# A change to a kernel

A Trainium2 kernel in Tile. Each change is traced through the code before it is run; then its result is given, and at the end why.

## The inputs

From the reference program:

~~~python
D_MODEL = 1024
BATCH = 1
SEQ = 512
DEPTH = 1
DEC_BATCH = 8
DEC_SEQ = 4
PAST_LEN = 512
PAGE_SIZE = 128
D_MIX = D_MODEL
H_ATT = 4
ATT_DQ = 64
ATT_KDIM = 2 * ATT_DQ
ATT_DV = D_MIX // 2 // H_ATT
H_ML = 4
ML_DH = D_MIX // 2 // H_ML
FFN_DIM = 2816
NUM_BUCKETS = 32
MAX_DISTANCE = 128
Q_BLOCK = 128
MLSTM_CHUNK = 64
EPS = 1e-6
D_IN = H_ATT * (2 * ATT_KDIM + ATT_DV) + 4 * H_ML * ML_DH + 2 * H_ML
kernel_name = 'hymba_diffattn_mlstm_macaron_step'
_drawn_inputs = setup_inputs
def setup_inputs(seed: int = 0) -> dict:
    key = jax.random.key(seed)
    ks = jax.random.split(key, 24)
    n_pages = PAST_LEN // PAGE_SIZE
    n_used = DEC_BATCH * n_pages
    n_phys = n_used + n_used // 4
    def nrm(k, shape, s):
        return jax.random.normal(k, shape, jnp.float32) * s
    x_prompt = nrm(ks[0], (BATCH, SEQ, D_MODEL), 1.0)
    x_sample = nrm(ks[1], (DEC_BATCH, DEC_SEQ, D_MODEL), 1.0)
    cache_k = nrm(ks[2], (DEPTH, n_phys, PAGE_SIZE, H_ATT, ATT_KDIM), 1.0)
    cache_v = nrm(ks[3], (DEPTH, n_phys, PAGE_SIZE, H_ATT, ATT_DV), 1.0)
    state_C = nrm(ks[4], (DEPTH, DEC_BATCH, H_ML, ML_DH, ML_DH), 0.1)
    state_n = nrm(ks[5], (DEPTH, DEC_BATCH, H_ML, ML_DH), 0.1)
    state_m = nrm(ks[6], (DEPTH, DEC_BATCH, H_ML), 1.0)
    page_table = jax.random.permutation(ks[7], n_phys)[:n_used].reshape(DEC_BATCH, n_pages).astype(jnp.int32)
    rel_bias = nrm(ks[8], (NUM_BUCKETS, H_ATT), 0.5)
    norm_gains = 1.0 + nrm(ks[9], (DEPTH, 6, D_MODEL), 0.05)
    ffn_w_gate = nrm(ks[10], (DEPTH, 2, D_MODEL, FFN_DIM), D_MODEL ** -0.5)
    ffn_w_up = nrm(ks[11], (DEPTH, 2, D_MODEL, FFN_DIM), D_MODEL ** -0.5)
    ffn_w_down = nrm(ks[12], (DEPTH, 2, FFN_DIM, D_MODEL), FFN_DIM ** -0.5)
    w_in = nrm(ks[13], (DEPTH, D_MODEL, D_IN), D_MODEL ** -0.5)
    b_i = nrm(ks[14], (DEPTH, 1, H_ML), 0.1)
    b_f = jnp.linspace(3.0, 6.0, H_ML, dtype=jnp.float32)[None, None, :] + nrm(ks[15], (DEPTH, 1, H_ML), 0.1)
    b_gates = jnp.concatenate([b_i, b_f], axis=1)
    lam_q = nrm(ks[16], (DEPTH, 2, ATT_DQ), 0.1)
    lam_k = nrm(ks[17], (DEPTH, 2, ATT_DQ), 0.1)
    attn_norm = 1.0 + nrm(ks[18], (DEPTH, ATT_DV), 0.05)
    mlstm_norm = 1.0 + nrm(ks[19], (DEPTH, ML_DH), 0.05)
    w_out = nrm(ks[20], (DEPTH, D_MIX, D_MODEL), D_MIX ** -0.5)
    return {'x_prompt': x_prompt, 'x_sample': x_sample, 'cache_k': cache_k, 'cache_v': cache_v,
            'state_C': state_C, 'state_n': state_n, 'state_m': state_m, 'page_table': page_table,
            'rel_bias': rel_bias, 'norm_gains': norm_gains, 'ffn_w_gate': ffn_w_gate, 'ffn_w_up': ffn_w_up,
            'ffn_w_down': ffn_w_down, 'w_in': w_in, 'b_gates': b_gates, 'lam_q': lam_q, 'lam_k': lam_k,
            'attn_norm': attn_norm, 'mlstm_norm': mlstm_norm, 'w_out': w_out}
def setup_inputs(seed=0):
    import zlib
    import numpy as np
    out = dict(_drawn_inputs(seed))
    spreads = {}
    factors = {'lam_q': 8.0, 'lam_k': 15.978, 'mlstm_norm': 2.971, 'attn_norm': 3.76}
    for name, (base, spread) in spreads.items():
        noise = np.random.default_rng([zlib.crc32(name.encode()), seed]).standard_normal(out[name].shape)
        drawn = base * np.exp(spread * noise) if base else spread * noise
        out[name] = __import__('jax').numpy.asarray(drawn.astype(out[name].dtype))
    for name, factor in factors.items():
        out[name] = (out[name] * factor).astype(out[name].dtype)
    return out
~~~

## The kernel

This version passes the check below. Parts that the changes do not touch are left out, as marked.

~~~python
import math
from contextlib import ExitStack
import numpy as np
import concourse.bass as bass
import concourse.tile as tile
from concourse import mybir
from concourse.bass import IndirectOffsetOnAxis
F32 = mybir.dt.float32
F32R = mybir.dt.float32r
I32 = mybir.dt.int32
AF = mybir.ActivationFunctionType
ALU = mybir.AluOpType
AX = mybir.AxisListType
PSUM = bass.MemoryType.PSUM
D = 1024
SEQ = 512
NB = 8
# ... lines 18 to 26 stand in the diff
H = 4
DH = 128
DQ = 64
FFN = 2816
KT = D // 128
KF = FFN // 128
# ... lines 33 to 46 stand in the diff
         "t15 h13 d13 m21 t16 h14 d14 m21 t17 h15 d15 m21 h16 d16 m21 h17 d17 m21 s01")
NQ = 2
AHEAD = 3
NBK = 32
MAXD = 128
# ... lines 52 to 63 left out
        self.cols = {}
        self.parts = []
# ... lines 66 to 68 left out
        self.cols[name] = (self.w, a.shape[0], a.shape[1])
# ... lines 70 to 142 left out
def _take(gen, n):
    for _ in range(n):
        next(gen)
def _run(*gens):
    while gens:
        gens = [g for g in gens if next(g, StopIteration) is not StopIteration]
class _Halves:
    def __init__(self, *tiles):
        self.tiles = tiles
    def __getitem__(self, key):
        p, k, *c = key
        if isinstance(k, slice):
            a, b = k.indices(KT)[:2]
            assert a // WK == (b - 1) // WK
            k, i = slice(a % WK, a % WK + b - a), a // WK
        else:
            k, i = k % WK, k // WK
        return self.tiles[i][(p, k, *c)]
class _Builder:
# ... lines 162 to 166 left out
        self.ctx = ctx
        self.cb, self.cm, self.cs = _constants()
    def cols(self, half):
        return slice(0, HA) if half == 0 else slice(HA, T)
    def hw(self, half):
        return HA if half == 0 else HB
    def load_raw(self, src, cols):
        nk = src.shape[1]
        t = self.raw.tile([128, 8, 256], F32, name="raw")
        self.nc.sync.dma_start(out=t[:, 0:nk, 0:cols], in_=src)
        return t
    def split(self, raw, nk, c0, pool=None, step=WK, into=None, r0=0):
        wh, wl = into or self.w_tiles(pool)
        w = []
        for k0 in range(0, nk, step):
            n = min(step, nk - k0)
            r = slice(r0 + k0, r0 + k0 + n)
            self.parts(raw[:, k0:k0 + n, c0:c0 + 128], wh[:, r], wl[:, r])
            w += [(wh[:, k, :], wl[:, k, :]) for k in range(r.start, r.stop)]
        return w
    def parts(self, src, high, low):
        self.nc.scalar.copy(out=high, in_=src)
        self.nc.vector.tensor_tensor(out=low, in0=src, in1=high.bitcast(F32), op=ALU.subtract)
    def w_tiles(self, pool=None):
        return [(pool or self.wt).tile([128, KT, 128], F32R, name=name) for name in ("wh", "wl")]
    def mm3(self, ps, w, xh, xl, k0, first, last):
        nc = self.nc
        for k, (wh, wl) in enumerate(w):
            st = first and k == 0
            sp = k0 + k == last - 1
            nc.tensor.matmul(ps, lhsT=wh, rhs=xh(k0 + k), start=st, stop=False)
            nc.tensor.matmul(ps, lhsT=wh, rhs=xl(k0 + k), start=False, stop=False)
            self.last_mm = nc.tensor.matmul(ps, lhsT=wl, rhs=xh(k0 + k), start=False, stop=sp).ins
            yield
# ... lines 201 to 203 left out
    def acc_tile(self, half):
        return self.acc.tile([128, 512], F32, name="acc")[:, 0:self.hw(half)]
    def smp_tile(self, half):
        return self.smp.tile([128, 512], F32, name="smp")[:, 0:self.hw(half)]
    def ps_tile(self):
        return self.aux.tile([128, 512], F32, name="aux")
    def table(self):
        self.tc.keep_in_program_order(self.nc.scalar.preload_act_table_set("natural_log_exp_and_others"))
    def rstd_act(self, src, dim, out):
        nc = self.nc
        n = out.shape[0]
        nc.scalar.activation(out=out, in_=src, func=AF.Ln, scale=1.0 / dim, bias=self.eps[0:n, 0:1])
        nc.scalar.activation(out=out, in_=out, func=AF.Exp, scale=-0.5)
    def rstd(self, ss, n, out):
        ps = self.ps_tile()
        self.nc.tensor.matmul(ps[:, 0:n], lhsT=self.ones, rhs=ss, start=True, stop=True)
        self.rstd_act(ps[:, 0:n], D, out)
    def h_tiles(self, half, ffn=False):
# ... lines 222 to 224 left out
    def h_high(self, half, k, gi, hh, xk=None):
        xk = self.X[:, k, self.cols(half)] if xk is None else xk
        self.nc.scalar.activation(out=hh[:, k, :], in_=xk, func=AF.Copy, scale=self.gain[:, gi * KT + k:gi * KT + k + 1])
    def h_low(self, half, k, gi, hh, hl, xk=None):
# ... lines 229 to 231 left out
    def h_sums(self, hs, half):
# ... lines 233 to 235 left out
        for k in range(KT):
            sq = ss if k == 0 else self.tmp.tile([128, HA], F32, name="sq", bufs=3)[:, 0:n]
            nc.scalar.activation(out=sq, in_=self.X[:, k, self.cols(half)], func=AF.Square)
            if k:
                nc.vector.tensor_tensor(out=ss, in0=ss, in1=sq, op=ALU.add)
            yield
        hs[half] = (*hs[half][:2], ss, None)
    def rs(self, hs, half):
        hh, hl, ss, r = hs[half]
        if r is None:
            if hs[1 - half][3] is None:
                self.r = self.rp.tile([128, T], F32, name="r")
            r = self.r[:, self.cols(half)]
            self.rstd(ss, self.hw(half), r)
            hs[half] = (hh, hl, ss, r)
        return r
# ... lines 252 to 264 stand in the diff
        self.last_sq = sq
        if not (first or hold):
            nc.vector.tensor_tensor(out=ss, in0=ss, in1=sq, op=ALU.add)
        self.last_evac = nc.scalar.activation(out=self.yt[half][:, m, :], in_=ps, func=AF.Copy, scale=g).ins
    def bridge_rstd(self, half):
        r = self.tmp.tile([128, HA], F32, name="rpost", bufs=1)[:, 0:self.hw(half)]
        self.rstd(self.ssp[half], self.hw(half), r)
        return r
    def bridge(self, half, r, gi, hs):
        nc = self.nc
        yt = self.yt[half]
        n = self.hw(half)
        hh, hl = self.h_tiles(half, gi == 4)
# ... lines 278 to 290 left out
        hs[half] = (hh, hl)
        _run(self.h_sums(hs, half))
        yield
    def ffn_views(self, li):
        return [self.i[n][0, li].rearrange("(k p) m -> p k m", p=128)
                for n in ("ffn_w_gate", "ffn_w_up", "ffn_w_down")]
    def ffn_first(self, li, between=None, lead=None):
        raws = lead or [self.raw.tile([128, 8, 256], F32, name="raw") for _ in range(2)]
        for sub in range(2):
            cs = slice(sub * 128, sub * 128 + 128)
# ... lines 301 to 309 left out
    def ffn_weights(self, li, first=None, skip=0):
        wg, wu, _ = self.ffn_views(li)
        for mc in range(KF // 2):
            cs = slice(mc * 256, mc * 256 + 256)
# ... lines 314 to 317 left out
            for sub in range(2):
                for r in (rg, ru):
                    if skip:
                        skip -= 1
                    else:
                        yield self.split(r, KT, sub * 128, step=KT)
    def u_tiles(self, li, ctx):
        return ctx.enter_context(self.tc.tile_pool(name="u%d" % li, bufs=1))
    def right_parts(self, gi, place, pool):
        nc = self.nc
        n = place[:, 0:KT]
        def scaled(k0):
            for k in range(k0, k0 + WK):
                nc.vector.scalar_tensor_tensor(out=n[:, k, :], in0=self.X[:, k, :],
                                               scalar=self.minus[:, gi * KT + k:gi * KT + k + 1], in1=self.r,
                                               op0=ALU.mult, op1=ALU.mult)
# ... lines 334 to 425 stand in the diff
        for u in range(PLAIN, KF, 2):
# ... lines 427 to 432 stand in the diff
                if u == PLAIN:
                    next(making, None)
                    if p == 5:
                        loaded = raws(u + 2)
                if p == 5:
                    plus(s3, g0, u0)
                    plus(u0, u0, u1)
                elif p == 6:
                    plus(u0, u0, g0)
                elif p == 3:
                    plus(u0, u0, g1)
                src = {1: g0, 2: g1, 4: u1, 7: s3}.get(p, u0)
                w = [x.rearrange("p (k a) m -> p k (a m)", a=2) for x in self.w_tiles()]
                self.parts(src, *w)
                for r in range(2):
                    if p == 1:
                        a.append(self.acc.tile([128, 512], F32, name="acc")[:, 0:HALF])
# ... lines 450 to 456 stand in the diff
                        x = uu[:, r, C0]
                        plus(x, ps, p1[:, r])
                        nc.scalar.activation(out=x, in_=x, func=AF.Silu, scale=-1.0)
                    elif p == 7:
                        plus(uu[:, r, C1], ps, p5[:, r])
                    elif p == 3:
                        x = u2[:, r]
                        plus(x, ps, x)
                        nc.scalar.activation(out=x, in_=x, func=AF.Silu, scale=-1.0)
                    elif p == 4:
                        x = uu[:, r, C0]
                        nc.vector.tensor_tensor(out=x, in0=ps, in1=x, op=ALU.mult)
                    if u == PLAIN:
                        next(beside, None)
# ... lines 471 to 489 stand in the diff
                nc.vector.tensor_tensor(out=sg, in0=pg, in1=self.rs(hs, half), op=ALU.mult)
                if early:
                    t = self.tmp.tile([128, HA], F32, name="sqe")[:, 0:n]
                    nc.scalar.activation(out=t, in_=sg, func=AF.Exp, scale=-1.0)
                    nc.scalar.activation(out=t, in_=t, func=AF.Ln, bias=1.0)
                    nc.scalar.activation(out=t, in_=t, func=AF.Exp, scale=-1.0)
# ... lines 496 to 499 left out
            def upper_out(pu, m, half):
                sg = sgs.pop((m, half))
                uu = self.tmp.tile([128, HA], F32, name="sqe")[:, 0:self.hw(half)]
# ... lines 503 to 520 left out
            if not lead:
                first = [self.mmh(p, x, hs, 0) for p, x in zip((pg, pu, pn), w)]
# ... lines 523 to 539 left out
            _run(second[2])
            pn = self.ps_tile()[:, 0:HA]
            self.rs(hs, 1)
            _run(self.mmh(pn, w, hs, 0))
            gate_out(ps[0], 0, 1)
            upper_out(ps[1], 0, 1)
            gate_out(ps[2], 1, 1)
            upper_out(pn, 1, 0)
            upper(1, 1, w)
            if lead:
                _run(lead)
# ... lines 551 to 559 stand in the diff
            def raws(m):
                if m == PLAIN:
                    g = place[:, KT:2 * OWN].rearrange("p k t -> p (k t)")[:, 0:2048].rearrange("p (k m) -> p k m", k=KT)
                else:
                    g = self.raw.tile([128, 8, 256], F32, name="raw")
                u = self.X.tiles[1].rearrange("p k t -> p (k t)")[:, 0:2048].rearrange("p (k m) -> p k m", k=KT)
                if (m - PLAIN) % 4 == 0:
                    u = small.tile([128, 8, 256], F32, name="rawx")
                for r, w in zip((g, u), views):
# ... lines 569 to 572 left out
            ahead, last = 2, len(jobs) - 3
            done, w = 0, None
            for i, (f, m, half) in enumerate(jobs[:last]):
                if i % 4 == 0:
                    w = {gate: weight(), upper: weight()}
                if i == 0:
                    first = raws(PLAIN)
                f(m, half, w[f])
                upto = max(0, steps * (i + 1 - ahead) // (last - ahead))
                for _ in range(done, upto):
                    next(making)
                done = upto
            def beside():
# ... lines 586 to 686 stand in the diff
        def steps():
            r = self.bridge_rstd(0)
            yield
            yield from self.bridge(0, r, gi, hs)
            ws[1].append(next(weights))
            with self.tc.issue_after(self.last_evac):
                ws[1].extend(next(weights) for _ in range(take - 1))
            yield
            with self.tc.issue_after(self.last_mm):
                r = self.bridge_rstd(1)
            _run(self.bridge(1, r, gi, hs))
            yield
        return hs, ws, steps()
    def memory(self):
        nc, tc, ec = self.nc, self.tc, self.ctx.enter_context
        self.per = ec(tc.tile_pool(name="per", bufs=1))
        self.h8 = ec(tc.tile_pool(name="h8", bufs=4))
        self.raw = ec(tc.tile_pool(name="raw", bufs=2))
        self.wt = ec(tc.tile_pool(name="wt", bufs=3))
        self.tmp = ec(tc.tile_pool(name="tmp", bufs=2))
        self.rp = ec(tc.tile_pool(name="rp", bufs=1))
        self.acc = ec(tc.tile_pool(name="accp", bufs=3, space=PSUM))
        self.aux = ec(tc.tile_pool(name="auxp", bufs=3, space=PSUM))
        self.smp = ec(tc.tile_pool(name="smpp", bufs=2, space=PSUM))
        per = self.per
        self.xp = ec(tc.tile_pool(name="xp", bufs=1))
        self.X = _Halves(self.x_tile(0), self.x_tile(1))
        self.base = per.tile([128, self.cb.w], F32, name="base")
        self.ident = self.base[:, 0:128]
        self.gain = per.tile([128, 48], F32, name="gain")
        self.minus = per.tile([128, 48], F32, name="minus")
# ... lines 718 to 721 left out
    def x_tile(self, i, shape=(128, WK, T), dtype=F32):
        return self.xp.tile(list(shape), dtype, name="X%d" % i)
    def setup(self):
        nc = self.nc
        order = self.tc.manual_schedule(engines={mybir.EngineType.PE})
        order.__enter__()
        self.table()
        xp = self.i["x_prompt"][0]
# ... lines 730 to 736 stand in the diff
        raws = [self.raw.tile([128, 8, 256], F32, name="raw") for _ in range(2)]
        nc.scalar.dma_start(out=raws[0][:, 0:WK, 0:128], in_=self.ffn_views(0)[0][:, 0:WK, 0:128])
        for kk in range(2):
            cs = slice(kk * 512, kk * 512 + 512)
            for b, (t0, n) in enumerate(BLOCKS[0]):
# ... lines 742 to 750 stand in the diff
            nc.tensor.matmul(gp[:, 0:128], lhsT=self.ones, rhs=self.ones, start=True, stop=True)
        gp = self.ps_tile()
        nc.tensor.transpose(gp[:, 0:48], gt, self.ident[0:48, 0:48])
        nc.vector.tensor_copy(out=self.gain, in_=gp[:, 0:48])
        for gi in (1, 5):
            s = self.gain[:, gi * KT:(gi + 1) * KT]
            nc.vector.tensor_scalar_mul(s, s, 0.5)
        nc.gpsimd.tensor_scalar_mul(self.minus, self.gain, -1.0)
        hs = [self.h_tiles(half, True) for half in range(2)]
        xps = {}
        def turn(half, k):
            c0 = half * HA
# ... lines 763 to 767 left out
        def parts(half, k):
            hh, hl = hs[half][:2]
            self.h_high(half, k, 0, hh, xps[half, k])
            self.h_low(half, k, 0, hh, hl, xps[half, k])
        def copy(half, k, f):
            f(out=self.X[:, k, self.cols(half)], in_=xps.pop((half, k)))
        def sums(*halves):
            _run(*(self.h_sums(hs, half) for half in halves))
        w = [[], [], []]
        ps = self.acc_tile(0), self.smp_tile(0), self.smp_tile(0)
        products = [self.mmh(*a, hs, 0) for a in zip(ps, w)]
        parted = {}
        def split(a, k0):
            if a not in parted:
                parted[a] = self.w_tiles()
            w[a].extend(self.split(first[a % 2][:, k0:], WK, a // 2 * 128, into=parted[a], r0=k0))
# ... lines 784 to 803 left out
        ps = self.ps_tile()
# ... lines 805 to 836 left out
        rows = gk.tile([128, 2], I32, name="rows")
        nc.vector.tensor_copy(out=rows, in_=scv("rows"))
# ... lines 839 to 852 left out
        ps = self.ps_tile()
# ... lines 854 to 877 left out
        raw = self.rp.tile([128, 8, 8], F32, name="raw_gates")
        nc.sync.dma_start(out=raw, in_=win[:, :, 28 * 128:28 * 128 + 8])
        w = []
        wh = self.wt.tile([128, KT, 128], F32R, name="wh")
        for k0 in range(0, KT, WK):
# ... lines 883 to 893 left out
        for k, (high, both) in enumerate(w):
# ... lines 895 to 908 left out
        m0 = gk.tile([H, NB], F32, name="m0")
# ... lines 910 to 964 left out
        for _ in range(6):
            yield
        ps = self.ps_tile()
# ... lines 968 to 975 left out
        cs = gk.tile([NS, H], F32, name="ccols")
# ... lines 977 to 983 left out
        rows = ex[:, 2].rearrange("a h t -> a (h t)")
# ... lines 985 to 990 left out
        ps = self.ps_tile()
# ... lines 992 to 1003 left out
        nc.scalar.copy(out=self.ds, in_=ds)
# ... lines 1005 to 1010 left out
        ps = self.ps_tile()
# ... lines 1012 to 1018 left out
        ps = self.acc_tile(half)
# ... lines 1020 to 1029 left out
        for half in range(2):
# ... lines 1031 to 1034 left out
        ps = self.ps_tile()
        for b in range(4):
            nc.tensor.transpose(ps[:, b * 128:b * 128 + 128], src[:, b * 128:b * 128 + 128], self.ident)
        nc.scalar.copy(out=dst, in_=ps.rearrange("p (b d) -> p b d", b=4))
    def head_out(self, y, rows, which):
        nc = self.nc
        ps = self.ps_tile()
# ... lines 1042 to 1068 left out
        self.ks = [self.pg.tile([128, 528], F32R, name="cs", bufs=2)[:, 0:SEQ] for _ in range(2)]
# ... lines 1070 to 1120 left out
        ps = self.ps_tile()
# ... lines 1122 to 1124 left out
        nc.scalar.copy(out=aT[:, 0:n], in_=ps[:, 0:n])
# ... lines 1126 to 1151 left out
            lg = self.smp.tile([128, 512], F32, name="smp")
# ... lines 1153 to 1165 left out
                        ps = self.smp.tile([128, 512], F32, name="smp")
# ... lines 1167 to 1180 left out
                    ps = self.smp.tile([128, 512], F32, name="smp")
# ... lines 1182 to 1189 left out
            ln = self.smp.tile([128, 512], F32, name="smp")
# ... lines 1191 to 1211 left out
            ps = self.smp.tile([128, 512], F32, name="smp")
# ... lines 1213 to 1217 left out
            ps2 = self.smp.tile([128, 512], F32, name="smp")
# ... lines 1219 to 1223 left out
            po = self.smp.tile([128, 512], F32, name="smp")
# ... lines 1225 to 1247 left out
            ps = self.smp.tile([128, 512], F32, name="smp")
# ... lines 1249 to 1286 left out
        ps = self.ps_tile()
# ... lines 1288 to 1296 left out
        last = None
# ... lines 1298 to 1332 left out
                C = self.pg.tile([128, 4, 132], F32, name="cs", bufs=2)
# ... lines 1334 to 1345 left out
        ps = self.ps_tile()
        sm = self.sm.rearrange("p a h t -> p (a h t)")
        last = [sm[:, a * 128 + 32 * h - 96:a * 128 + 32 * h + 32] for a in (1, 2)]
# ... lines 1349 to 1372 left out
        ns = self.ps_tile()
# ... lines 1374 to 1396 left out
        ps = self.ps_tile()
# ... lines 1398 to 1407 left out
        ps = self.ps_tile()
# ... lines 1409 to 1420 left out
        ps = self.acc_tile(half)
# ... lines 1422 to 1436 left out
    def mix(self, hs, ws, gpost, finish, before):
# ... lines 1438 to 1441 left out
        xd = tc.dram_tile([128, KT, T], F32, name="x_keep")
# ... lines 1443 to 1452 left out
        with ExitStack() as ctx:
# ... lines 1454 to 1509 left out
            self.pg = ec(tc.tile_pool(name="pg", bufs=2))
# ... lines 1511 to 1582 left out
            def tiles(last, pool):
                for m in range(last):
                    if m % 2 == 0:
                        raw = self.load_raw(wo[:, :, m * 128:m * 128 + 256], 256)
                    yield m, self.split(raw, KT, m % 2 * 128, pool)
            gen = tiles(KT, None)
            ws = [next(gen) for _ in range(KEPT)]
# ... lines 1590 to 1607 left out
        self.ha = self.ctx.enter_context(tc.tile_pool(name="ha1", bufs=4))
        with tc.tile_pool(name="wt2", bufs=KT - KEPT) as pool:
            ws.extend(tiles(KT - KEPT, pool))
            for i, w in enumerate(ws):
                mat(i, *w, 1)
                if i < 1 + A_STEPS:
                    next(finish)
        next(finish)
        def rest():
            next(finish)
            yp.__exit__(None, None, None)
            yield
        return rest()
    def final(self):
# ... lines 1622 to 1636 stand in the diff
                    plain(t0, n, x, kk)
        def turn(i, kk, last):
            t0, n, _ = blocks[1][i]
            ps = self.ps_tile() if i else self.smp.tile([128, 512], F32, name="smp")
            for k in sorted(range(kk * 4, kk * 4 + 4), key=lambda k: k == last):
                c = (k - kk * 4) * 128
                nc.tensor.transpose(ps[0:n, c:c + 128], self.yt[1][:, k, t0 - HA:t0 - HA + n], self.ident)
            return ps[0:n]
# ... lines 1645 to 1657 stand in the diff
            xk = self.X[:, k:k + 4, 0:HA]
            yk = self.yt[0][:, k:k + 4, :]
            nc.vector.tensor_tensor(out=yk, in0=yk, in1=r.unsqueeze(1).to_broadcast([128, 4, HA]), op=ALU.mult)
            nc.vector.tensor_tensor(out=xk, in0=xk, in1=yk, op=ALU.add)
        yield
        yield
        for t0, n, x in blocks[0]:
            for kk in range(2):
# ... lines 1666 to 1682 stand in the diff
    def build(self):
        self.memory()
        hs2, ws2, fin = self.next_h(2, self.mix_weights(), 3)
        with ExitStack() as ctx:
            self.ha = ctx.enter_context(self.tc.tile_pool(name="ha0", bufs=4))
            u = self.u_tiles(0, ctx)
            start = self.setup()
            hs, first, ready, done = next(start)
            self.ffn(0, hs, (self.ffn_weights(0, first, 3), ready), 0, 1, fin, None, u, start, done)
# ... lines 1692 to 1704 left out
def kernel(**inputs):
# ... lines 1706 to 1708 left out
    arrays, ins, outs = {}, {}, {}
# ... lines 1710 to 1712 left out
    for name, a in data.items():
        arrays[f"in_{name}_dram"] = a
        ins[name] = nc.dram_tensor(f"in_{name}_dram", a.shape, mybir.dt.from_np(a.dtype), kind="ExternalInput").ap()
    for i, (name, shape) in enumerate(_OUTS):
        outs[name] = nc.dram_tensor(f"out_{i}_dram", shape, F32, kind="ExternalOutput").ap()
# ... lines 1718 to 1722 left out
~~~

## The check

Each version is built for the chip and then run in the instruction-level simulator with its race detector on. The run must end, and the outputs must be finite and agree with the reference within bounds. A version can fail by a data race, a semaphore race, a deadlock, NaN or inf, wrong values, a read of memory that it has not written, or a refusal by the build. The simulator fills memory that was never written with NaN and refuses most reads of bytes that still belong to an earlier tile. Tile gives a tile its slot at its first write; tiles of one tag take their slots in the order in which the code first writes them, while other ready work may be reordered; a deadlock over slots is found when the kernel is built.

## Change 1, to the kernel above

~~~diff
--- before.py
+++ after.py
@@ -18,9 +18,9 @@
 NT = 4
 NS = NB * NT
 T = SEQ + NS
-HA = 288
+HA = T // 2
 HB = T - HA
-BLOCKS = (((0, 128), (128, 128), (256, 32)), ((288, 128), (416, 128)))
+BLOCKS = tuple(tuple((c + t, min(128, HA - t)) for t in range(0, HA, 128)) for c in (0, HA))
 PAST = 512
 PAGE = 128
 NPG = PAST // PAGE
@@ -33,14 +33,14 @@
 BAND = slice(128 - NS, 128)
 WK = 4
 PLAIN = 4
-KEEP = 8
-OWN = 6
-LEAD = 3
+KEEP = 16
+OWN = KF - KEEP
+KH = KEEP // 2
 HALF = T // 2
 PRODUCTS = (1, 5, 6, 2, 7, 3, 4)
+DOWN = (5, 1, 6, 2, 7, 4)
 A_STEPS = 5
 KEPT = 3
-TAIL = 3
 WARM = 15
 SETUP = ("t00 t01 t02 t03 t04 h00 h01 a00 h02 w00 a01 t05 h03 a02 t06 t07 m04 h04 w04 w10 d03 h05 a05 m14 "
          "h06 w14 d04 a06 h07 a07 t10 t11 m04 t12 m14 w20 w24 h10 d10 m21 t13 h11 d11 m21 t14 h12 d12 m21 "
@@ -252,13 +252,13 @@
     def post_tiles(self, pool, name):
         self.yt = [pool.tile([128, KT, HA], F32, name=name)[:, :, 0:self.hw(half)] for half in range(2)]
         self.ssp = [self.tmp.tile([128, HA], F32, name="ssp%d" % half, bufs=1)[:, 0:self.hw(half)] for half in range(2)]
-    def post_evac(self, ps, m, half, gi, first, hold=False, x=None, minus=False):
-        nc = self.nc
-        if x is not None:
+    def post_evac(self, ps, m, half, gi, first, hold=False, add=False, minus=False):
+        nc = self.nc
+        if add:
             y = self.yt[half][:, m, :]
-            nc.vector.tensor_tensor(out=y, in0=ps, in1=x, op=ALU.subtract if minus else ALU.add)
+            nc.vector.tensor_tensor(out=y, in0=ps, in1=y, op=ALU.add)
             ps = y
-        g = self.gain[:, gi * KT + m:gi * KT + m + 1]
+        g = (self.minus if minus else self.gain)[:, gi * KT + m:gi * KT + m + 1]
         ss = self.ssp[half]
         sq = ss if first else self.tmp.tile([128, HA], F32, name="sqe")[:, 0:self.hw(half)]
         nc.scalar.activation(out=sq, in_=ps, func=AF.Square)
@@ -334,92 +334,53 @@
         scaled(0)
         yield
         h8 = self.h8, "h8"
-        making = self.factors({1: (pool, "t"), 5: (pool, "t"), 6: (pool, "t"), 2: h8, 7: h8, 3: h8, 4: h8}, n)
+        places = {p: [(pool, "t")] if p in (1, 5, 6) else [h8] for p in PRODUCTS}
+        quarters = [tuple(n[:, k:k + WK, c:c + HALF] for k in (0, WK) for c in (0, HALF))]
+        making = self.factors(places, quarters, PRODUCTS)
         for _ in range(2):
             next(making)
             yield
         scaled(WK)
         yield from making
-    def factors(self, places, n):
-        nc = self.nc
-        self.t = t = {}
-        n11, n12, n21, n22 = (n[:, k:k + WK, c:c + HALF] for k in (0, WK) for c in (0, HALF))
-        def parts(p, src):
-            place = places[p]
-            t[p] = x = place() if callable(place) else place[0].tile([128, 2, WK, HALF], F32R, name=place[1])
-            self.parts(src, x[:, 0], x[:, 1])
+    def factors(self, places, ns, order):
+        nc = self.nc
+        self.t = t = {p: [] for p in order}
         def less(out, x, y):
             nc.vector.tensor_tensor(out=out, in0=x, in1=y, op=ALU.subtract)
         def neither(out, x, y):
             nc.vector.scalar_tensor_tensor(out=out, in0=x, scalar=-1.0, in1=y, op0=ALU.mult, op1=ALU.subtract)
-        parts(1, n11)
-        yield
-        less(n11, n11, n12)
-        parts(5, n11)
-        yield
-        neither(n11, n22, n11)
-        parts(6, n11)
-        yield
-        parts(2, n21)
-        yield
-        neither(n21, n21, n11)
-        less(n12, n22, n12)
-        parts(7, n12)
-        yield
-        parts(3, n22)
-        yield
-        parts(4, n21)
-        yield
-    def seven(self, ps, p, w, k0=0, cs=slice(0, 128)):
-        nc = self.nc
-        high, low = self.t[p][:, 0], self.t[p][:, 1]
+        for p in order:
+            for i, (n11, n12, n21, n22) in enumerate(ns):
+                if p == 5:
+                    less(n11, n11, n12)
+                elif p == 6:
+                    neither(n11, n22, n11)
+                elif p == 7:
+                    less(n12, n22, n12)
+                elif p == 4:
+                    neither(n21, n21, n11)
+                pool, name = places[p][i]
+                x = pool.tile([128, 2, WK, HALF], F32R, name=name)
+                t[p].append(x)
+                self.parts({1: n11, 5: n11, 6: n11, 2: n21, 7: n12, 3: n22, 4: n21}[p], x[:, 0], x[:, 1])
+                yield
+    def seven(self, ps, p, w, cs=slice(0, 128), first=False, last=False):
+        nc = self.nc
         wh, wl = w
-        for k in range(WK):
-            st = k == 0 and p in (1, 5, 2)
-            sp = k == WK - 1 and p in (2, 3, 4)
-            nc.tensor.matmul(ps, lhsT=wh[:, k0 + k, cs], rhs=high[:, k, :], start=st, stop=False, skip_group_check=True)
-            nc.tensor.matmul(ps, lhsT=wh[:, k0 + k, cs], rhs=low[:, k, :], start=False, stop=False, skip_group_check=True)
-            self.last_mm = nc.tensor.matmul(ps, lhsT=wl[:, k0 + k, cs], rhs=high[:, k, :], start=False, stop=sp,
+        n = WK * len(self.t[p])
+        for k in range(n):
+            high, low = (self.t[p][k // WK][:, a, k % WK, :] for a in range(2))
+            st = first and k == 0
+            sp = last and k == n - 1
+            nc.tensor.matmul(ps, lhsT=wh[:, k, cs], rhs=high, start=st, stop=False, skip_group_check=True)
+            nc.tensor.matmul(ps, lhsT=wh[:, k, cs], rhs=low, start=False, stop=False, skip_group_check=True)
+            self.last_mm = nc.tensor.matmul(ps, lhsT=wl[:, k, cs], rhs=high, start=False, stop=sp,
                                             skip_group_check=True).ins
-    def seven_down(self, w, x0, x1):
-        nc = self.nc
-        a, b = (self.ps_tile()[:, 0:HALF] for _ in range(2))
-        c = self.smp.tile([128, 512], F32, name="smp")[:, 0:HALF]
-        p1, p5, u2 = (self.tmp.tile([128, HA], F32, name="sq", bufs=3)[:, 0:HALF] for _ in range(3))
-        C0, C1 = slice(0, HALF), slice(HALF, T)
-        g0, u0, g1, u1 = (w[:, k:k + WK, m:m + 128] for k in (0, WK) for m in (0, 128))
-        src = {1: g0, 2: g1, 4: u1, 7: g0}
-        def sum_(out, x, y, op=ALU.add):
-            nc.vector.tensor_tensor(out=out, in0=x, in1=y, op=op)
-        for i, p in enumerate(PRODUCTS):
-            k0 = i % 2 * WK
-            if p == 5:
-                sum_(u0, u0, u1)
-            elif p == 6:
-                sum_(u0, u0, g0)
-                sum_(g0, u0, u1, ALU.subtract)
-            elif p == 3:
-                sum_(u0, u0, g1)
-            if k0 == 0:
-                parted = self.w_tiles()
-            self.parts(src.get(p, u0), *(x[:, k0:k0 + WK] for x in parted))
-            ps = {5: b, 3: b, 2: c}.get(p, a)
-            self.seven(ps, p, parted, k0)
-            if p in (1, 5, 6):
-                nc.scalar.copy(out={1: p1, 5: p5, 6: u2}[p], in_=ps)
-            elif p == 2:
-                sum_(x0[:, C0], ps, p1)
-            elif p == 7:
-                sum_(x1[:, C1], ps, p5)
-            elif p == 3:
-                sum_(x0[:, C1], ps, u2)
-            else:
-                nc.scalar.copy(out=x1[:, C0], in_=ps)
-    def quadrants(self, loaded, raws, small, put, beside, making):
+    def quadrants(self, loaded, raws, small, kept, put, beside, making):
         nc = self.nc
         flat = self.X.tiles[0].rearrange("p k t -> p (k t)")
         s3 = flat[:, 0:1024].rearrange("p (k m) -> p k m", k=WK)
-        uu = flat[:, 1024:1024 + 2 * T].rearrange("p (a t) -> p a t", a=2)
+        space = flat[:, 1024:1024 + 2 * T].rearrange("p (a t) -> p a t", a=2)
         C0, C1 = slice(0, HALF), slice(HALF, T)
         def plus(out, x, y):
             nc.vector.tensor_tensor(out=out, in0=x, in1=y, op=ALU.add)
@@ -427,6 +388,7 @@
             (g0, g1), (u0, u1) = ((r[:, 0:WK], r[:, WK:KT]) for r in loaded)
             if PLAIN < u < KF - 2:
                 loaded = raws(u + 2)
+            uu = kept(u) if u < KEEP else space
             p1, p5, u2 = (small.tile([128, 2, HALF], F32, name=name) for name in ("p1", "p5", "u2"))
             a, b = [], []
             for p in PRODUCTS:
@@ -450,7 +412,7 @@
                     elif p == 5:
                         b.append(self.ps_tile()[:, 0:HALF])
                     ps = b[r] if p in (5, 3) else self.smp.tile([128, 512], F32, name="smp")[:, 0:HALF] if p == 2 else a[r]
-                    self.seven(ps, p, w, 0, slice(r * 128, r * 128 + 128))
+                    self.seven(ps, p, w, slice(r * 128, r * 128 + 128), p in (1, 5, 2), p in (2, 3, 4))
                     if p in (1, 5, 6):
                         nc.scalar.copy(out={1: p1, 5: p5, 6: u2}[p][:, r], in_=ps)
                     elif p == 2:
@@ -471,19 +433,19 @@
                 if p == 3:
                     x = uu[:, :, C1]
                     nc.vector.tensor_tensor(out=x, in0=x, in1=u2, op=ALU.mult)
-            put(u, uu)
+            if u >= KEEP:
+                put(u, uu)
     def ffn(self, li, hs, ws, gpre, gpost, finish, before=None, u=None, lead=None, done=None):
         nc, tc = self.nc, self.tc
         wd = self.ffn_views(li)[2]
         gen, ready = ws
-        tail = TAIL if li else TAIL + 1
         def weight():
             return ready.pop(0) if ready else next(gen)
         with ExitStack() as ctx:
             own = u if u is not None else self.u_tiles(li, ctx)
             rows = {}
             sgs = {}
-            spill = tc.dram_tile([128, KEEP, T], F32, name="u_keep%d" % li)
+            spill = tc.dram_tile([128, PLAIN, T], F32, name="u_keep%d" % li)
             def gate_out(pg, m, half, early=False):
                 n = self.hw(half)
                 sg = self.tmp.tile([128, HA], F32, name="sq", bufs=3)[:, 0:n]
@@ -551,9 +513,9 @@
             xd = tc.dram_tile([128, KT, T], F32, name="x_ffn%d" % li)
             for k in range(0, KT, WK):
                 nc.gpsimd.dma_start(out=xd[:, k:k + WK], in_=self.X[:, k:k + WK])
-            factors = tc.tile_pool(name="t%d" % li, bufs=3)
+            factors = ctx.enter_context(tc.tile_pool(name="t%d" % li, bufs=3))
             place = own.tile([128, 2 * OWN, T], F32, name="u")
-            making = self.right_parts(gpre, place, factors.__enter__())
+            making = self.right_parts(gpre, place, factors)
             more = tc.tile_pool(name="more%d" % li, bufs=1)
             small = more.__enter__()
             views = self.ffn_views(li)
@@ -586,101 +548,133 @@
                 for f, m, half in jobs[last:]:
                     f(m, half, w[f])
                     yield
+            ns = []
+            def kept(m):
+                if not ns:
+                    ns.extend(self.ha.tile([128, WK, T], F32, name="ha") for _ in range(KEEP // WK))
+                    nc.gpsimd.dma_start(out=ns[0], in_=spill)
+                return ns[m // WK][:, m % WK:m % WK + 2, :]
             def put(m, uu):
-                if m < KEEP:
-                    nc.gpsimd.dma_start(out=spill[:, m:m + 2, :], in_=uu)
+                i = 2 * (m - KEEP)
+                if i == 0:
+                    self.own = own.tile([128, 2 * OWN, T], F32R, name="u")
+                s = self.own[:, i:i + 4].rearrange("p (a b) t -> p a b t", a=2)
+                self.parts(uu, s[:, 0], s[:, 1])
+                rows.update({m + a: (s[:, 0, a, :], s[:, 1, a, :]) for a in range(2)})
+            self.quadrants(first, raws, small, kept, put, beside(), making)
+            more.__exit__(None, None, None)
+            self.down(li, ns, rows, factors, ctx.enter_context(tc.tile_pool(name="late%d" % li, bufs=2)), xd, gpost,
+                      finish)
+    def down(self, li, ns, rows, factors, late, xd, gpost, finish):
+        nc, tc = self.nc, self.tc
+        wd = self.ffn_views(li)[2]
+        t, h8 = (factors, "t"), (self.h8, "h8")
+        self.table()
+        self.post_tiles(self.h8, "h8")
+        y = self.yt
+        places = {1: (t, t), 5: (h8, h8), 6: (t, h8), 2: (h8, t), 7: (t, t), 4: (h8, h8), 3: (t, t)}
+        halves = [slice(0, HALF), slice(HALF, T)]
+        quarters = [tuple(ns[2 * a + i][:, :, c] for a in range(2) for c in halves) for i in range(2)]
+        making = self.factors(places, quarters, (1, 5, 6, 2, 7, 4, 3))
+        def rows_of(a, j, up, n=KH):
+            c = 512 * up + 256 * j
+            return wd[:, a * KH:a * KH + n, c:c + 256]
+        def raw(a, up, n=KH, pool=None):
+            ts = []
+            for j in range(2):
+                x = pool(j) if pool else self.raw.tile([128, 8, 256], F32, name="raw")
+                nc.sync.dma_start(out=x[:, 0:n], in_=rows_of(a, j, up, n))
+                ts.append(x)
+            return ts
+        def more(ts, j, a, up):
+            nc.gpsimd.dma_start(out=ts[j], in_=rows_of(a, j, up), accum_op=ALU.add)
+        def parted(ts, i, n=KH):
+            w = self.w_tiles()
+            self.parts(ts[i // 2][:, 0:n, i % 2 * 128:i % 2 * 128 + 128], *(x[:, 0:n] for x in w))
+            return w
+        def plain(ps, w, half, k0, n, first, last):
+            sl = halves[half]
+            wh, wl = w
+            for k in range(k0, k0 + n):
+                h, low = (x[:, sl] for x in rows[KEEP + k])
+                nc.tensor.matmul(ps, lhsT=wh[:, k, :], rhs=h, start=first and k == k0, stop=False, skip_group_check=True)
+                nc.tensor.matmul(ps, lhsT=wh[:, k, :], rhs=low, start=False, stop=False, skip_group_check=True)
+                self.last_mm = nc.tensor.matmul(ps, lhsT=wl[:, k, :], rhs=h, start=False,
+                                                stop=last and k == k0 + n - 1, skip_group_check=True).ins
+        u = raw(2, 1, OWN)
+        g0 = raw(0, 0, KH, lambda j: self.x_tile(j, (128, KH, 256)))
+        sums = raw(0, 1, KH, lambda j: late.tile([128, KH, 256], F32, name="late%d" % li))
+        for j in range(2):
+            more(sums, j, 1, 1)
+        lead = [(i, 1, [0, 1]) for i in range(4)] + [(i, 0, [0]) for i in range(4)]
+        held = []
+        def close():
+            i, up, hs, w, ps = held.pop(0)
+            for half, p in zip(hs, ps):
+                plain(p, w, half, OWN - 2, 2, False, True)
+                nc.scalar.activation(out=y[half][:, 4 * up + i, :], in_=p, func=AF.Copy, scale=-1.0 if up else 1.0)
+        for i, up, hs in lead:
+            if i == 0 and not up:
+                u = raw(2, 0, OWN)
+            w = parted(u, i, OWN)
+            ps = [self.ps_tile()[:, 0:HALF] if (i + half) % 2 else self.acc_tile(0) for half in hs]
+            for half, p in zip(hs, ps):
+                plain(p, w, half, 0, OWN - 2, True, False)
+            held.append((i, up, hs, w, ps))
+            if len(held) > 1:
+                close()
+            if i < 2 and up:
+                _take(making, 2)
+        close()
+        g1 = raw(1, 0)
+        a = []
+        left = {5: sums, 1: g0, 6: sums, 2: g1, 7: g0}
+        for p in DOWN:
+            if p == 7:
+                u1 = raw(1, 1)
+                left[4] = u1
+            for i in range(4):
+                w = parted(left[p], i)
+                if p == 1:
+                    a.append(self.acc_tile(0) if i < 3 else self.smp_tile(0))
+                ps = self.ps_tile()[:, 0:HALF] if p in (5, 2) else a[i]
+                if i % 2 and p in (5, 6):
+                    more(sums, i // 2, p - 5, 0)
+                if i % 2 and p == 6:
+                    more(g0, i // 2, 0, 1)
+                self.seven(ps, p, w, first=p in (5, 1, 2), last=p in (5, 2, 4))
+                m0, m1 = y[0][:, i, :], y[1][:, i, :]
+                if p == 5:
+                    nc.scalar.copy(out=m1, in_=ps)
+                    x = y[1][:, 4 + i, :]
+                    nc.vector.tensor_tensor(out=x, in0=ps, in1=x, op=ALU.add)
+                elif p == 1:
+                    nc.vector.tensor_tensor(out=m0, in0=ps, in1=m0, op=ALU.add)
+                elif p == 6:
+                    nc.vector.tensor_tensor(out=m1, in0=ps, in1=m1, op=ALU.add)
+                elif p == 2:
+                    self.post_evac(ps, i, 0, gpost, i == 0, add=True)
+                elif p == 7:
+                    self.post_evac(ps, 4 + i, 1, gpost, i == 0, add=True, minus=True)
                 else:
-                    i = 2 * (m - KEEP)
-                    if i == 0:
-                        self.own = own.tile([128, 2 * OWN, T], F32R, name="u")
-                    if i < 2 * OWN:
-                        s = self.own[:, i:i + 4].rearrange("p (a b) t -> p a b t", a=2)
-                    else:
-                        s = self.ha.tile([128, 2, 2, T], F32R, name="ha")
-                    self.parts(uu, s[:, 0], s[:, 1])
-                    rows.update({m + a: (s[:, 0, a, :], s[:, 1, a, :]) for a in range(2)})
-            self.quadrants(first, raws, small, put, beside(), making)
-            more.__exit__(None, None, None)
-            factors.__exit__(None, None, None)
-            late = ctx.enter_context(tc.tile_pool(name="late%d" % li, bufs=1))
-            for k in range(0, KEEP, WK):
-                nc.gpsimd.dma_start(out=self.X[:, k:k + WK], in_=spill[:, k:k + WK])
-            h8 = self.h8, "h8"
-            places = {p: (late, "late%d_%d" % (li, p)) for p in (1, 5, 6, 2)}
-            free = [self.h8.tile([128, 2, WK, HALF], F32R, name="h8") for _ in range(2)]
-            places[7], places[3] = lambda: free[0], lambda: free[1]
-            places[4] = lambda: self.x_tile(0, (128, 2, WK, HALF), F32R)
-            making = self.factors(places, self.X)
-            last_x = late.tile([128, tail - 2, T], F32, name="x%d" % li)
-            if li == 1:
-                self.short = late.tile([NS, D], F32, name="short")
-            self.table()
-            self.post_tiles(self.h8, "h8")
-            added = [self.X[:, WK + i % 4, :] for i in range(KT - tail)] + [last_x[:, i, :] for i in range(tail - 2)]
-            groups = [(KEEP, OWN), (KEEP + OWN, KF - KEEP - OWN)]
-            def tiles(m):
-                cs = slice(m * 128, m * 128 + 128)
-                r = self.raw.tile([128, 16, 128], F32, name="raw")
-                n = 0
-                for k0, nk in groups:
-                    nc.sync.dma_start(out=r[:, n:n + nk], in_=wd[:, k0:k0 + nk, cs])
-                    n += nk
-                n = 0
-                for k0, nk in groups:
-                    yield k0, self.split(r[:, n:], nk, 0)
-                    n += nk
-            def evac(m, half, p, hold=False):
-                self.post_evac(p, m, half, gpost, m == 0, hold, added[m][:, self.cols(half)], m % 2)
-            def product(m, halves, ws, hold=False):
-                ps = [self.acc_tile(half) for half in halves]
-                for k0, w in ws:
-                    for half, p in zip(halves, ps):
-                        sl = self.cols(half)
-                        _run(self.mm3(p, w, lambda k: rows[k][0][:, sl], lambda k: rows[k][1][:, sl], k0, k0 == KEEP, KF))
-                for half, p in zip(halves, ps):
-                    if m < LEAD:
-                        nc.scalar.copy(out=self.yt[half][:, m, :], in_=p)
-                    else:
-                        evac(m, half, p, hold)
-            def seven(m):
-                w = self.load_raw(wd[:, 0:KEEP, m * 128:m * 128 + 256], 256)
-                self.seven_down(w, *added[m:m + 2])
-            product(0, (0, 1), tiles(0))
-            w = tiles(1)
-            w = [next(w), *w]
-            _take(making, 4)
-            product(1, (0, 1), w)
-            _run(making)
-            for m in range(2, LEAD):
-                product(m, (0, 1), tiles(m))
-            for m in range(KT - tail):
-                if m % 2 == 0:
-                    seven(m)
-                if m >= LEAD:
-                    product(m, (0, 1), tiles(m))
-                    continue
-                for half in range(2):
-                    evac(m, half, self.yt[half][:, m, :])
-            if tail % 2 == 0:
-                seven(KT - tail)
-            x = late.tile([128, 2, T], F32, name="late%d_1" % li)
-            added.extend(x[:, i, :] for i in range(2))
-            seven(KT - 2)
-            self.X = _Halves(self.x_tile(0), self.x_tile(1))
-            with tc.issue_after(self.last_mm):
+                    self.post_evac(ps, 4 + i, 0, gpost, False, add=True, minus=True)
+                if p != 5 and i < 2:
+                    next(making)
+            if p == 7:
+                self.X = _Halves(self.x_tile(0), self.x_tile(1))
                 for k in range(0, KT, WK):
                     nc.gpsimd.dma_start(out=self.X[:, k:k + WK], in_=xd[:, k:k + WK])
-            for m in range(KT - tail, KT - 1):
-                product(m, (0,), tiles(m))
-            w = list(tiles(KT - 1))
-            product(KT - 1, (0,), w)
-            next(finish)
-            product(KT - 1, (1,), w)
-            for i in range(1, tail):
-                w = list(tiles(KT - 1 - i))
-                _take(finish, A_STEPS * i // (tail - 1) - A_STEPS * (i - 1) // (tail - 1))
-                product(KT - 1 - i, (1,), w, li == 1 and i == tail - 1)
-            next(finish)
+        _run(making)
+        u = raw(2, 0, OWN, lambda j: self.ha.tile([128, OWN, 256], F32, name="ha"))
+        next(finish)
+        for i in range(4):
+            w = parted(sums, i)
+            ps = self.acc_tile(1)
+            self.seven(ps, 3, w, first=True)
+            _take(finish, A_STEPS * i // 3 - A_STEPS * max(0, i - 1) // 3)
+            plain(ps, parted(u, i, OWN), 1, 0, OWN, False, True)
+            self.post_evac(ps, i, 1, gpost, False, li == 1 and i == 3, add=True)
+        next(finish)
     def next_h(self, gi, weights, take):
         hs = [None, None]
         ws = (weights, [])
@@ -730,7 +724,7 @@
         xs = self.i["x_sample"].rearrange("b t d -> (b t) d")
         early = self.tc.tile_pool(name="early", bufs=1)
         pool = early.__enter__()
-        xt = pool.tile([128, 5, D], F32, name="xt")
+        xt = pool.tile([128, 6, D], F32, name="xt")
         gt = pool.tile([48, 128], F32, name="gt")
         nc.scalar.dma_start(out=self.base, in_=self.i["c_base"])
         nc.scalar.dma_start(out=gt, in_=self.i["norm_gains"][0].rearrange("g (k p) -> (g k) p", p=128))
@@ -742,9 +736,11 @@
                 nc.sync.dma_start(out=xt[0:n, b, cs], in_=xp[t0:t0 + n, cs])
         def second():
             for b, (t0, n) in enumerate(BLOCKS[1]):
-                n0 = min(t0 + n, SEQ) - t0
-                nc.sync.dma_start(out=xt[0:n0, 3 + b, :], in_=xp[t0:t0 + n0, :])
-            nc.sync.dma_start(out=xt[n0:n0 + NS, 4, :], in_=xs)
+                n0 = max(0, min(t0 + n, SEQ) - t0)
+                if n0:
+                    nc.sync.dma_start(out=xt[0:n0, 3 + b, :], in_=xp[t0:t0 + n0, :])
+                if n0 < n:
+                    nc.sync.dma_start(out=xt[n0:n, 3 + b, :], in_=xs[t0 + n0 - SEQ:t0 + n - SEQ, :])
         first = self.ffn_first(0, second, raws)
         gp = self.smp.tile([128, 512], F32, name="smp")
         for _ in range(WARM):
@@ -1622,15 +1618,14 @@
         nc = self.nc
         yp = self.o["y_prompt"][0]
         ys = self.o["y_sample"].rearrange("b t d -> (b t) d")
-        xt = [self.h8.tile([128, 2, D], F32, name="h8") for _ in range(2)]
-        xs = self.short
-        blocks = [[(t0, n, x) for (t0, n), x in zip(BLOCKS[half], (xt[half][:, 0, :], xt[half][:, 1, :], xs))]
-                  for half in range(2)]
+        xt = [self.ha.tile([128, 2, D], F32, name="ha") for _ in range(3)]
+        blocks = [[(t0, n, x) for (t0, n), x in zip(BLOCKS[half], (xt[half][:, 0, :], xt[half][:, 1, :],
+                                                                   xt[2][0:16, half, :]))] for half in range(2)]
         def plain(t0, n, x, kk):
             ps = self.ps_tile()
             for k in range(4):
                 nc.tensor.transpose(ps[0:n, k * 128:k * 128 + 128], self.X[:, kk * 4 + k, t0:t0 + n], self.ident)
-            nc.scalar.copy(out=x[:, kk * 512:kk * 512 + 512], in_=ps[0:n, :])
+            nc.scalar.copy(out=x[0:n, kk * 512:kk * 512 + 512], in_=ps[0:n, :])
         def before():
             for t0, n, x in blocks[1]:
                 for kk in range(2):
@@ -1645,13 +1640,20 @@
         def out(i, kk, ps, r):
             t0, n, x = blocks[1][i]
             cs = slice(kk * 512, kk * 512 + 512)
-            xv = x[:, cs]
-            nc.vector.scalar_tensor_tensor(out=xv, in0=ps, scalar=r, in1=xv, op0=ALU.mult, op1=ALU.add)
-            n0 = min(t0 + n, SEQ) - t0
+            xv = x[0:n, cs]
+            if n < 128:
+                z = small[0:n, cs]
+                nc.scalar.activation(out=z, in_=ps, func=AF.Copy, scale=r[0:n])
+                nc.gpsimd.tensor_tensor(out=xv, in0=xv, in1=z, op=ALU.add)
+            else:
+                nc.vector.scalar_tensor_tensor(out=xv, in0=ps, scalar=r, in1=xv, op0=ALU.mult, op1=ALU.add)
+            n0 = max(0, min(t0 + n, SEQ) - t0)
             if n0 < n:
-                nc.scalar.dma_start(out=ys[:, cs], in_=xv[n0:n])
-            nc.sync.dma_start(out=yp[t0:t0 + n0, cs], in_=xv[0:n0])
+                nc.scalar.dma_start(out=ys[t0 + n0 - SEQ:t0 + n - SEQ, cs], in_=xv[n0:n])
+            if n0:
+                nc.sync.dma_start(out=yp[t0:t0 + n0, cs], in_=xv[0:n0])
         before()
+        small = self.ha.tile([128, 2, D], F32, name="ha")[:, 0, :]
         yield
         r = self.bridge_rstd(0)
         for k in range(0, KT, 4):
@@ -1666,17 +1668,17 @@
                 plain(t0, n, x, kk)
             nc.sync.dma_start(out=yp[t0:t0 + n], in_=x)
             yield
-        rt = self.tmp.tile([128, 2], F32, name="rt")
-        sums = [self.acc.tile([128, 512], F32, name="acc")[:, 0:1] for _ in range(2)]
+        rt = self.tmp.tile([128, 3], F32, name="rt")
+        sums = [self.acc.tile([128, 512], F32, name="acc")[0:n, 0:1] for _, n in BLOCKS[1]]
         for ss in (self.ssp[1], self.last_sq):
             for i, (t0, n, _) in enumerate(blocks[1]):
                 nc.tensor.matmul(sums[i], lhsT=ss[:, t0 - HA:t0 - HA + n], rhs=self.ones[:, 0:1],
                                  start=ss is not self.last_sq, stop=ss is self.last_sq)
-        for i in range(2):
-            self.rstd_act(sums[i], D, rt[:, i:i + 1])
-        last = KT - TAIL
+        for i, x in enumerate(sums):
+            self.rstd_act(x, D, rt[0:x.shape[0], i:i + 1])
+        last = 3
         for kk in (1 - last // 4, last // 4):
-            for i in range(2):
+            for i in range(3):
                 out(i, kk, turn(i, kk, last), rt[:, i:i + 1])
         yield
         yield
~~~

### Trace

1. The diff, hunk by hunk.
   - Constants: HA becomes 272 (T = 544, so HB = 272), BLOCKS has three blocks per half, KEEP = 16, OWN = 22 − 16 = 6, KH = 8. DOWN is added, TAIL and LEAD go.
   - `post_evac`: `add=`, and `minus=` picks the gain column.
   - `factors`: lists of quarter sets and an order. `seven`: explicit `first`/`last`. `seven_down` is removed.
   - `quadrants`: `uu` is `kept(u)` for u < 16, else `space`. `put` runs only for u >= 16.
   - `ffn`: `spill` shrinks to PLAIN = 4 rows, `kept` makes four "ha" tiles and loads `ns[0]` from `spill`, and pool "t" stays open.
   - `down` replaces the down projection (tags h8, t, ha, late, raw, wt, acc, aux, smp).
   - `setup`, `final`: a 16-row third block in each half; staging moves to "ha".

2. Token blocks. For c = 0: (0,128), (128,128), (256,16). For c = 272: (272,128), (400,128), (528,16). In `second`, block 400 has n0 = 112, and xs[0:16] goes to rows 112:128. Block 528 has n0 = 0, and xs[16:32] goes to rows 0:16. `xt` has six indices, 0 to 5. All 32 sample rows arrive once, and `out` uses the same arithmetic for its stores.

3. Row sizes. An "ha" tile [128,4,544] F32 is 8704 bytes. A factor tile 2·4·272·4 is 8704, and a `yt` tile 8·272·4 is 8704. The `final` tile is 8192. `place[:, KT:2*OWN]` holds 4·544 = 2176 elements, enough for the 2048 read. The late pool holds two 8·256·4 = 8192-byte tiles; the full SBUF total cannot be formed from the printed lines.

4. `seven` flags in `quadrants`. Products 1, 5 and 2 pass `first`; 2, 3 and 4 pass `last`, as the old conditions did. With one quarter set n = 4, so k // WK is 0 and the weight index runs 0..3. The start clears its bank's bits once, and the chains 1-6-7-4 and 5-3 then add. This matches the Trainium skill's PSUM page: the first matmul clears, the rest accumulate.

5. `kept` by hand at its first call. `quadrants` begins with u = PLAIN = 4. The line `uu = kept(u) if u < KEEP else space` runs before `for p in PRODUCTS`. `ns` is empty, so four tiles are made and `nc.gpsimd.dma_start(out=ns[0], in_=spill)` is traced. It reads all of `spill`: rows 0, 1, 2, 3 over 544 columns. Later trips give ns[1][:,0:2] for u = 4, ns[1][:,2:4] for 6, and ns[3][:,2:4] for 14. Nothing else fills ns[0].

6. Are rows 0..3 all written by then? Before `quadrants` the loop is `for i, (f, m, half) in enumerate(jobs[:last])` with `last = len(jobs) - 3`. The final three jobs sit in `beside()`, a generator: `for f, m, half in jobs[last:]: f(m, half, w[f]); yield`. Creating it runs nothing. Its first `next(beside, None)` stands inside the r loop at p = 1, after the first `seven`. So three plain jobs are traced after the load of step 5.

7. What do those jobs produce? Weights change every four jobs (`i % 4 == 0`) and hold both `gate` and `upper`, so four jobs cover one row chunk: two functions by two halves. `upper_out` begins with `sgs.pop((m, half))`, so each upper follows its gate, and the last job must be an upper. With PLAIN = 4 that is row 3. At least its upper for one half is among the last three. The store line of `upper_out` and the list `jobs` are left out. The printed old code, however, refilled X rows from `spill` for all KEEP rows, while `put` covered only m >= 4; the plain rows therefore reach `spill` from the plain path.

8. Does anything reorder the load behind those stores? Dependencies are recorded in the order of tracing. The load comes first, so a later store to row 3 is a write after a read and waits for it. Moving "ready work" cannot reverse that edge. The old read, `nc.gpsimd.dma_start(out=self.X[:, k:k + WK], in_=spill[:, k:k + WK])`, stood after `self.quadrants(...)` had returned, when `beside` was exhausted; the diff removes that protection. At li = 0, part of row 3 has never been written when ns[0] is loaded.

9. Might this be a deadlock instead? If the four "ha" slots hold the h tiles, the load waits for the first to be released, which needs the matmuls of `beside`. On PE those come at p = 1 and p = 5, before the first write of ns[1] at p = 2. They read h and weights, not `spill`. The late stores wait for the load, but the matmuls do not wait for the stores. No cycle shows, so the load does execute.

10. `down`, factor slots. Before DOWN, `_take(making, 2)` runs twice: P1 in two t, P5 in two h8 beside two `yt`. During p = 1 P6 takes the third t and an h8 freed by P5. During p = 6 P2 takes one h8 and one t. P7, P4 and P3 follow as the earlier products finish. Each slot is freed by a product already issued on PE. No cycle here.

11. `down`, PSUM and values. `a` holds three acc tiles and one smp across products 1, 6, 7, 4; products 5 and 2 use aux. The lead fills y[0][:, i], y[0][:, 4+i] and y[1][:, 4+i]. Product 5 overwrites only y[1][:, i], which has no lead value. The final loop adds product 3 and the OWN rows there. Mid-chain reads touch the same bank as later matmuls, but Tile orders same-bank pairs.

12. `final` slots. `u` takes two ha slots, xt[0] and xt[1] the other two. xt[2] waits for u[0], whose last read is `parted(u, 1)`. `small` waits for u[1], read last at i = 3. The transposes of `before` hold at most three aux tiles meanwhile. `sums` uses three acc slots after the last acc tile. No failure follows.

13. Weighing. The arithmetic, block split and slot rotation close. The one fault is the early load of `spill` into ns[0], certain on every schedule because tracing order fixes it. The unwritten DRAM portion of row 3 is read at the first FFN, before any down product. It should appear first as a read of memory that was never written; if the load itself were let through, NaN would follow through P1 and P5. The hidden store line is the remaining doubt.

Verdict before the run: it reads memory that it has not written, or goes out of bounds (chance of passing: 15 in 100).

### Result

The version produced NaN or inf.

~~~text
NonfiniteError: u_keep0_410 has 69632 nan elements, 25%
~~~

## Trying a fix

Step 5 found it, with steps 6 to 8: `ns[0]` is loaded from `spill` before `beside()` runs. `u_keep0_410` is that tile at li = 0; 69632 = 128·544 is one of its four rows, the stated 25%, so all of row 3 was unwritten.

~~~diff
--- before.py
+++ after.py
@@ -553,5 +553,4 @@
                 if not ns:
                     ns.extend(self.ha.tile([128, WK, T], F32, name="ha") for _ in range(KEEP // WK))
-                    nc.gpsimd.dma_start(out=ns[0], in_=spill)
                 return ns[m // WK][:, m % WK:m % WK + 2, :]
             def put(m, uu):
@@ -563,4 +562,5 @@
                 rows.update({m + a: (s[:, 0, a, :], s[:, 1, a, :]) for a in range(2)})
             self.quadrants(first, raws, small, kept, put, beside(), making)
+            nc.gpsimd.dma_start(out=ns[0], in_=spill)
             more.__exit__(None, None, None)
             self.down(li, ns, rows, factors, ctx.enter_context(tc.tile_pool(name="late%d" % li, bufs=2)), xd, gpost,
~~~

`quadrants` calls `next(beside, None)` fourteen times at u = PLAIN, enough for the three jobs, so the load now follows every store of row 3 and precedes `down`. No tile is added. The "ha" tiles are now first written in the order ns[1], ns[2], ns[3], ns[0], over four slots. The factor signs, weight sums and slot rotation of `down` recount correctly, but the simulated run has not yet reached `down`; a hidden race there is the main risk. Chance of passing: 77 in 100.

The patched version passed the check.

The pass confirms that the early load was the fault and that the rest of the change meets the check; the patched version was not run on a chip. The patch cures it. A load in `kept` at u = 6 would also be traced after those stores, since three `next(beside, None)` calls trace the three jobs. The row's number, 3, rests on the left-out `jobs` list and store lines.

## Why change 1 failed

Tile orders accesses to a DRAM tile as they are traced, so a load traced before a store is never made to wait for it; calling `beside()` traces nothing until `next`. The rule comes from the code and from Tile's dependency tracking. Before the change, the reload of `spill` stood after `self.quadrants(...)` had returned. A chip would be harmed too (not run): the DMA would fetch stale DRAM bytes for that row, giving wrong products in `down`.

The trace in hindsight. The cause was found, but the kind of failure expected first was not what came. Steps 5 to 8 decided it. Step 8's "part of row 3 has never been written" says too little: the count is a whole row. Step 13's "It should appear first as a read of memory that was never written" is false: the message is a nonfinite report on the DRAM tile, since unwritten memory is filled with NaN. Step 7 rested on the left-out `jobs` list and `upper_out` store; the count of one full row supports it.

The patched version keeps the rest of the change, so in the simulator the slot, flag and block reasoning of steps 2 to 4, 10 and 11 stands, and so does step 12's conclusion that no failure follows; the order of the load in step 9 was the failing version's only. Step 12's slot assignment is false: `before()` writes only the tiles of `blocks[1]`, which are `xt[1]` and `xt[2]`, so these two take the slots beside `u`, and `xt[0]`, first written later by the loop over `blocks[0]`, is the tile that waits for u[0].

To carry over. When a reload of a spilled DRAM tile moves earlier in a kernel built from generators, list which `next` calls still owe stores to it, because, of the writes to the tile, Tile makes a read wait only for those traced before it; the same holds for any read of a tile. Compare the NaN count with one row of the tile to see how much was not yet stored; the count alone does not name the row.
